# A change to a kernel

A Trainium2 kernel in Tile for eight cores. Each change is traced through the code before it is run; then its result is given, and at the end why.

## The reference

~~~python
import math
import jax, jax.numpy as jnp
from jax import lax
import numpy as np
D_MODEL = 1024
BATCH = 1
SEQ = 1024
DEPTH = 2
HEAD_DIM = 64
D_ATTN = D_MODEL // 2
ATTN_HEADS = D_ATTN // HEAD_DIM
Q_BLOCK = 128
D_CONV = D_MODEL // 4
CONV_K = 3
D_POOL = D_MODEL // 4
POOL_WINDOWS = (2, 4, 8, 16)
POOL_GROUPS = len(POOL_WINDOWS)
POOL_GROUP_DIM = D_POOL // POOL_GROUPS
POOL_OUT_DIM = D_MODEL // POOL_GROUPS
N_BRANCHES = 3
D_FF = -(-8 * D_MODEL // (3 * 256)) * 256
EPS = 1e-6
IN_SIZES = (D_ATTN, D_ATTN, D_ATTN, ATTN_HEADS, D_CONV, D_CONV, D_CONV, D_POOL, N_BRANCHES * D_MODEL)
D_IN = sum(IN_SIZES)
IN_SPLITS = tuple(int(v) for v in np.cumsum(IN_SIZES)[:-1])
kernel_name = "fox_conv_pool_gated_hybrid"
def rmsnorm(x, g):
    xf = x.astype(jnp.float32)
    y = xf * lax.rsqrt(jnp.mean(xf * xf, axis=-1, keepdims=True) + EPS)
    return (y * g.astype(jnp.float32)).astype(x.dtype)
def forgetting_attention(q, k, v, logf):
    S = q.shape[2]
    c = jnp.cumsum(logf, axis=-1)
    scale = HEAD_DIM ** -0.5
    outs = []
    for i in range(S // Q_BLOCK):
        q0, q1 = i * Q_BLOCK, (i + 1) * Q_BLOCK
        qb = q[:, :, q0:q1]
        kb = k[:, :, :q1]
        vb = v[:, :, :q1]
        logits = jnp.einsum('bhqd,bhkd->bhqk', qb, kb, preferred_element_type=jnp.float32) * scale
        logits = logits + (c[:, :, q0:q1, None] - c[:, :, None, :q1])
        causal = (q0 + jnp.arange(Q_BLOCK))[:, None] >= jnp.arange(q1)[None, :]
        logits = jnp.where(causal, logits, -jnp.inf)
        p = jax.nn.softmax(logits, axis=-1)
        outs.append(jnp.einsum('bhqk,bhkd->bhqd', p.astype(vb.dtype), vb))
    return jnp.concatenate(outs, axis=2)
def short_conv_mixer(u, b_gate, c_gate, w):
    S = u.shape[1]
    z = c_gate * u
    zp = jnp.pad(z, ((0, 0), (CONV_K - 1, 0), (0, 0)))
    conv = w[0] * zp[:, 0:S]
    for j in range(1, CONV_K):
        conv = conv + w[j] * zp[:, j:j + S]
    return b_gate * conv
def pooling_mixer(u, w_grp, scale):
    Bsz, S, _ = u.shape
    uf = u.astype(jnp.float32)
    cs = jnp.cumsum(uf, axis=1)
    t = jnp.arange(S, dtype=jnp.float32)
    groups = []
    for g, w in enumerate(POOL_WINDOWS):
        sl = slice(g * POOL_GROUP_DIM, (g + 1) * POOL_GROUP_DIM)
        csg = cs[:, :, sl]
        lagged = jnp.pad(csg[:, :S - w], ((0, 0), (w, 0), (0, 0)))
        counts = jnp.minimum(t + 1.0, float(w))[None, :, None]
        groups.append((csg - lagged) / counts - uf[:, :, sl])
    d = jnp.stack(groups, axis=2).astype(u.dtype)
    out = jnp.einsum('bsgc,gcd->bsgd', d, w_grp).reshape(Bsz, S, D_MODEL)
    return out * scale
def setup_float32(seed: int = 0) -> dict:
    key = jax.random.key(0)
    ks = jax.random.split(key, 16)
    nrm = lambda k, shape, fan_in: jax.random.normal(k, shape, jnp.float32) * (fan_in ** -0.5)
    return {
        "x": jax.random.normal(ks[0], (BATCH, SEQ, D_MODEL), jnp.float32),
        "norm_mix_g": 1.0 + 0.02 * jax.random.normal(ks[1], (DEPTH, D_MODEL), jnp.float32),
        "w_in": nrm(ks[2], (DEPTH, D_MODEL, D_IN), D_MODEL),
        "forget_b": jax.random.uniform(ks[3], (DEPTH, ATTN_HEADS), jnp.float32, 2.0, 5.0),
        "q_norm_g": 1.0 + 0.02 * jax.random.normal(ks[4], (DEPTH, HEAD_DIM), jnp.float32),
        "k_norm_g": 1.0 + 0.02 * jax.random.normal(ks[5], (DEPTH, HEAD_DIM), jnp.float32),
        "w_attn_out": nrm(ks[6], (DEPTH, D_ATTN, D_MODEL), D_ATTN),
        "conv_w": nrm(ks[7], (DEPTH, CONV_K, D_CONV), CONV_K),
        "w_conv_out": nrm(ks[8], (DEPTH, D_CONV, D_MODEL), D_CONV),
        "pool_w": nrm(ks[9], (DEPTH, POOL_GROUPS, POOL_GROUP_DIM, POOL_OUT_DIM), POOL_GROUP_DIM),
        "pool_scale": 1.0 + 0.1 * jax.random.normal(ks[10], (DEPTH, D_MODEL), jnp.float32),
        "w_o": nrm(ks[11], (DEPTH, D_MODEL, D_MODEL), D_MODEL),
        "norm_ffn_g": 1.0 + 0.02 * jax.random.normal(ks[12], (DEPTH, D_MODEL), jnp.float32),
        "w_ffn_in": nrm(ks[13], (DEPTH, D_MODEL, 2 * D_FF), D_MODEL),
        "w_ffn_out": nrm(ks[14], (DEPTH, D_FF, D_MODEL), D_FF),
    }
def reference_float32(x, norm_mix_g, w_in, forget_b, q_norm_g, k_norm_g, w_attn_out, conv_w,
              w_conv_out, pool_w, pool_scale, w_o, norm_ffn_g, w_ffn_in, w_ffn_out):
    Bsz, S, _ = x.shape
    def heads(t):
        return t.reshape(Bsz, S, ATTN_HEADS, HEAD_DIM).transpose(0, 2, 1, 3)
    for l in range(DEPTH):
        h = rmsnorm(x, norm_mix_g[l])
        proj = h @ w_in[l]
        q, k, v, f_logit, cx, cb, cc, px, gate_logit = jnp.split(proj, IN_SPLITS, axis=-1)
        qh = rmsnorm(heads(q), q_norm_g[l])
        kh = rmsnorm(heads(k), k_norm_g[l])
        vh = heads(v)
        logf = jax.nn.log_sigmoid((f_logit + forget_b[l]).astype(jnp.float32)).transpose(0, 2, 1)
        a = forgetting_attention(qh, kh, vh, logf).transpose(0, 2, 1, 3).reshape(Bsz, S, D_ATTN)
        y_attn = a @ w_attn_out[l]
        y_conv = short_conv_mixer(cx, cb, cc, conv_w[l]) @ w_conv_out[l]
        y_pool = pooling_mixer(px, pool_w[l], pool_scale[l])
        g = jax.nn.sigmoid(gate_logit).reshape(Bsz, S, N_BRANCHES, D_MODEL)
        merged = g[:, :, 0] * y_attn + g[:, :, 1] * y_conv + g[:, :, 2] * y_pool
        x = x + merged @ w_o[l]
        h = rmsnorm(x, norm_ffn_g[l])
        gt, up = jnp.split(h @ w_ffn_in[l], 2, axis=-1)
        x = x + (jax.nn.silu(gt) * up) @ w_ffn_out[l]
    return x
_drawn_inputs = setup_float32
def setup_float32(seed=0):
    import zlib
    import numpy as np
    out = dict(_drawn_inputs(seed))
    spreads = {}
    factors = {'q_norm_g': 8.0, 'k_norm_g': 8.0, 'norm_ffn_g': 3.173}
    for name, (base, spread) in spreads.items():
        noise = np.random.default_rng([zlib.crc32(name.encode()), seed]).standard_normal(out[name].shape)
        drawn = base * np.exp(spread * noise) if base else spread * noise
        out[name] = __import__('jax').numpy.asarray(drawn.astype(out[name].dtype))
    for name, factor in factors.items():
        out[name] = (out[name] * factor).astype(out[name].dtype)
    return out
def setup_inputs():
    return {k: jnp.asarray(v).astype(jnp.bfloat16) for k, v in setup_float32(0).items()}
def reference(**inputs):
    out = reference_float32(**{k: v.astype(jnp.float32) for k, v in inputs.items()})
    return jax.tree.map(lambda v: v.astype(jnp.bfloat16), out)
~~~

## The kernel

This version passes the check below. Parts that the changes do not touch are left out, as marked.

~~~python
import numpy as np
import ml_dtypes
from concourse import mybir
import concourse.bass as bass
BF = mybir.dt.bfloat16
F32 = mybir.dt.float32
FH = mybir.dt.float16
I32 = mybir.dt.int32
AF = mybir.ActivationFunctionType
ALU = mybir.AluOpType
AX = mybir.AxisListType
EPS = 1e-6
GROUPS = [list(range(8))]
def input_shard_spec():
    ax = ("core_a", "core_b", "hbm")
    return {
        "forget_b": (None, ax),
        "conv_w": (None, None, ax),
    }
def _consts():
    i = np.arange(128)
    ident = np.eye(128)
    triu = (i[:, None] <= i[None, :]).astype(np.float64)
    sh1 = (i[None, :] == i[:, None] + 1).astype(np.float64)
    sh2 = (i[None, :] == i[:, None] + 2).astype(np.float64)
    co1 = (i[None, :] == i[:, None] + 1 - 128).astype(np.float64)
    co2 = (i[None, :] == i[:, None] + 2 - 128).astype(np.float64)
    mask = np.where(i[None, :] > i[:, None], -1e30, 0.0)
    ones = np.ones((128, 128))
    base = np.concatenate([ident, triu, sh1, sh2, co1, co2, mask, ones], axis=1)
    bands = np.zeros((8, 128, 384))
    for core in range(8):
        w = (2, 4, 8, 16)[core // 2]
        d = i[None, :] - i[:, None]
        cur = np.where((d >= 0) & (d < w), 1.0 / w, 0.0) - ident
        dp = i[None, :] + 128 - i[:, None]
        prev = np.where((dp >= 0) & (dp < w), 1.0 / w, 0.0)
        cnt = np.minimum(i + 1, w)[None, :]
        first = np.where((d >= 0) & (d < w), 1.0 / cnt, 0.0) - ident
        bands[core] = np.concatenate([cur, prev, first], axis=1)
    return base.astype(ml_dtypes.bfloat16), bands.astype(ml_dtypes.bfloat16)
def kernel(tc, ins, outs):
    nc = tc.nc
    out = outs[0]
    base_np, bands_np = _consts()
    base_d = nc.inline_tensor(base_np, name="cbase")
    bands_d = nc.inline_tensor(bands_np, name="cbands")
    from collections import deque
    from contextlib import ExitStack
    es = ExitStack()
    W = es.enter_context(tc.sbuf_pool(name="w", bufs=1))
    P = es.enter_context(tc.sbuf_pool(name="p", bufs=1))
    PS = es.enter_context(tc.psum_pool(name="ps", bufs=1))
    pid = nc.sync.partition_id()
    dma = nc.sync.dma_start
    last_pe = [None]
    def matmul(*a, **k):
        last_pe[0] = nc.tensor.matmul(*a, **k)
        return last_pe[0]
    def transpose(*a):
        last_pe[0] = nc.tensor.transpose(*a)
        return last_pe[0]
    def bank(name, dt=F32):
        return PS.tile([128, 512 if dt == F32 else 1024], dt, name=name, tag="b", bufs=8)
    pend = deque()
    def after(inst, on):
        tc.add_manual_dep(inst.ins, on.ins.name,
                          mybir.DependencyInfo(mybir.DependencyClass.Sync, mybir.DependencyReason.DATA), reason="pace")
    budget = [-2.0]
    hold = [False]
    flying = []
    share = [0.9]
    def pace(us):
        if not pend:
            budget[0] = min(budget[0], 0.0)
            return
        budget[0] = min(budget[0] + us * share[0], 2.5)
        while pend and budget[0] >= pend[0][0] and not hold[0]:
            cost, fn, _ = pend.popleft()
            budget[0] -= cost
            i = fn()
            if last_pe[0] is not None:
                after(i, last_pe[0])
            if cost > 0.6:
                if len(flying) >= 2:
                    after(i, flying[-2])
                flying.append(i)
    def quiet(on):
        hold[0] = on
    late = {}
    def need(*key):
        while any(p[2] == key for p in pend):
            i = pend.popleft()[1]()
            if last_pe[0] is not None:
                after(i, last_pe[0])
        for fn in late.pop(key, []):
            i = fn()
            if last_pe[0] is not None:
                after(i, last_pe[0])
    def flush():
        while pend:
            pend.popleft()[1]()
    SU = W.tile([128, 24, 1024], BF, name="SU", tag="wfo")
    for i in range(4):
        dma(out=SU[:, i, :], in_=ins["x"][0, i * 128:(i + 1) * 128, :])
    X0 = SU[:, 10, :]
    CB = W.tile([128, 8, 128], BF, name="CB")
    cbv = base_d[:, :].rearrange("p (a b) -> p a b", a=8)
    nc.scalar.dma_start(out=CB[:, 0, :], in_=cbv[:, 0, :])
    ident, triu, sh1, sh2, co1, co2, maskn, ones = [CB[:, i, :] for i in range(8)]
    gvec = W.tile([128, 4, 8], BF, name="gvec")
    gvf = W.tile([128, 4, 8], F32, name="gvf")
    def load_g(i):
        src = ins["norm_mix_g" if i < 2 else "norm_ffn_g"][i % 2].rearrange("(k p) -> p k", p=128)
        late["g", i] = [lambda: nc.vector.tensor_copy(gvf[:, i, :], gvec[:, i, :])]
        return dma(out=gvec[:, i, :], in_=src)
    dma(out=gvec[:, 0, :], in_=ins["norm_mix_g"][0].rearrange("(k p) -> p k", p=128))
    wt = {}
    bands = W.tile([128, 3, 128], BF, name="bands")
    def load_weights(l, which):
        wi = ins["w_in"]
        def cols(off, n):
            return wi[l, :, bass.ds(pid * n + off, n)].rearrange("(k p) f -> p k f", p=128)
        def q(us, **kw):
            pend.append((us, lambda: dma(**kw), (which, l)))
        if which == "tok":
            t = W.tile([128, 8, 321], BF, name=f"wtok{l}", tag="wtok")
            sm = W.tile([128, 4], BF, name=f"sm{l}", tag="sm")
            cw = W.tile([128, 3, 32], BF, name=f"cw{l}", tag="cw")
            smf = W.tile([128, 2], F32, name=f"smf{l}", tag="smf")
            for j in range(3):
# ... lines 132 to 136 left out
            q(0.05, out=sm[64:128, 1:2], in_=ins["k_norm_g"][l].rearrange("(p o) -> p o", o=1))
            q(0.05, out=sm[:, 2:3], in_=ins["forget_b"][l:l + 1, :].broadcast_to([128, 1]))
            q(0.2, out=cw[:], in_=ins["conv_w"][l:l + 1].broadcast_to([128, 3, 32]))
            late["tok", l] = [
                lambda: nc.vector.scalar_tensor_tensor(out=smf[64:128, 0:1], in0=sm[64:128, 0:1], scalar=0.125,
# ... lines 142 to 144 left out
        elif which == "gate":
            t = W.tile([128, 3, 8, 128], BF, name=f"wg{l}", tag="wg")
# ... lines 147 to 149 left out
        elif which == "mix":
            pw = pwt[0:64]
            sc = W.tile([64, 1024], BF, name=f"psc{l}", tag="psc")
            cv = W.tile([128, 2, 1024], BF, name=f"wc{l}", tag="wc")
            a = W.tile([128, 4, 1024], BF, name=f"wa{l}", tag="wa")
            o = W.tile([128, 8, 1024], BF, name=f"wo{l}", tag="wo")
            pend.append((0.4, lambda: dma(out=pw, in_=ins["pool_w"][l].rearrange("g p f -> p g f")), ("pool", l)))
            pend.append((0.2, lambda: dma(out=sc[:], in_=ins["pool_scale"][l:l + 1, :].broadcast_to([64, 1024])), ("pool", l)))
            late["pool", l] = [lambda: nc.vector.tensor_tensor(
                out=pw, in0=pw, in1=sc[:].rearrange("p (g f) -> p g f", g=4), op=ALU.mult)]
# ... lines 160 to 167 left out
        elif which == "fi":
            t = W.tile([128, 8, 704], BF, name=f"wfi{l}", tag="wfi")
            def fcols(off, n):
                return ins["w_ffn_in"][l, :, bass.ds(pid * 352 + off, n)].rearrange("(k p) f -> p k f", p=128)
# ... lines 172 to 177 left out
        elif which == "fo":
            t = W.tile([128, 8, 3, 1024], BF, name=f"wfo{l}", tag="wfo")
# ... lines 180 to 183 left out
            for r in (0, 4):
                pend.append((1.7, lambda r=r: dma(out=t[0:96, r:r + 3, 2, :],
                                                  in_=src[r:r + 3, 256:352, :].rearrange("r p d -> p r d")), ("fo2", l)))
                pend.append((0.6, lambda r=r: dma(out=t[96:128, r:r + 3, 2, :],
                                                  in_=src[r + 3, 256:352, :].rearrange("(b p) d -> p b d", b=3)), ("fo2", l)))
            wt["fo", l] = t
    xT = [W.tile([128, 8, 64], F32, name=f"xT{c}") for c in range(2)]
    kaug = W.tile([98, 1024], FH, name="kaug")
    qaug = W.tile([98, 1024], FH, name="qaug")
    Tt = [W.tile([128, 4, 194], BF, name=f"T{c}") for c in range(2)]
    nc.gpsimd.memset(qaug[64:96, :], 0.0)
    nc.gpsimd.memset(qaug[64:66, :], 32.0)
    nc.gpsimd.memset(kaug[64:96, :], 0.0)
    nc.gpsimd.memset(kaug[96:98, :], -32.0)
    for c in range(2):
        nc.gpsimd.memset(Tt[c][:, :, 0:2], 1.0)
    pwt = W.tile([128, 4, 256], BF, name="pw")
    Dt = [W.tile([128, 4, 64], BF, name=f"Dk{c}") for c in range(2)]
    ct = W.tile([128, 4, 98], FH, name="ct")
    att = W.tile([128, 4, 128], BF, name="att")
    nc.vector.memset(ct[:], 0.0)
    nc.vector.memset(pwt[64:128], 0.0)
    for c in range(2):
        nc.vector.memset(Dt[c][64:128], 0.0)
    nc.vector.memset(att[:, :, 0:64], 0.0)
    idh = W.tile([128, 128], FH, name="idh")
    nc.vector.tensor_copy(idh[:], ident)
    actp = [W.tile([128, 3, 8, 64], BF, name=f"actp{c}") for c in range(2)]
    Zt = [W.tile([128, 5, 32], BF, name=f"Z{c}") for c in range(2)]
    nc.gpsimd.memset(Zt[0][:, 0, :], 0.0)
    opened = []
    def exchange(dst, src, stream, **pat):
        want = 1 if opened else 24
        opened.append(stream)
        with tc.collective(replica_groups=GROUPS, shared_outs=[dst], sems=want, stream=stream) as cc:
            recv = cc.sems[0]
            inc = cc.remote_dma_broadcast_einops(dst, src, remote_sem=recv, **pat)
            cc.wait_inc(recv, inc, acquire=[dst])
            return cc.last_trigger
    def allgather(dst, src, stream):
        return exchange(dst, src, stream, repeat="R p f -> S p R f")
    def alltoall(dst, src, stream):
        return exchange(dst, src, stream, rearrange="R p S f -> S p R f")
    hello = P.tile([128, 8, 8], BF, name="hello")
    hello_r = P.tile([128, 8, 8], BF, name="hello_r")
    nc.vector.memset(hello[:], 0.0)
    alltoall(hello_r[:], hello[:], "hello")
    hT, NS = {}, {}
    MAGIC = float(0x5F3759DF - 0x40000000 - 0x400000)
    def rsqrt_23(w, y, t):
        V = nc.vector
        V.tensor_scalar(out=y.bitcast(I32), in0=w.bitcast(I32), scalar1=-0.5, scalar2=MAGIC, op0=ALU.mult, op1=ALU.add)
        V.tensor_tensor(out=t, in0=y, in1=y, op=ALU.mult)
        V.tensor_tensor(out=t, in0=t, in1=w, op=ALU.mult)
        V.scalar_tensor_tensor(out=t, in0=t, scalar=5.0 / 3, in1=t, op0=ALU.add, op1=ALU.mult)
        V.scalar_tensor_tensor(out=y, in0=t, scalar=1.25, in1=y, op0=ALU.add, op1=ALU.mult)
    def gather_h(c, h, q):
        H = P.tile([128, 8, 256], FH, name="H", tag=f"H{c}{q}")
        allgather(H[:], h[:, q].rearrange("p t k -> p (t k)"), f"h{c}{q}")
        hT[c, q] = H[:].rearrange("p r (t k) -> p r k t", k=4)
    def hk(c, k):
        return hT[c, k // 4][:, :, k % 4, :]
    def update_norm(c, gi, pos, scale):
        x = xT[c]
        sq = P.tile([128, 8, 64], BF, name="sq", tag=f"sq{c}")
        xg = P.tile([128, 8, 64], F32, name="xg", tag=f"xg{c}")
        for hf in range(2):
            hs = slice(4 * hf, 4 * hf + 4)
            i = nc.vector.scalar_tensor_tensor(out=x[:, hs], in0=pos[hf][:, 0:256].rearrange("p (m t) -> p m t", m=4),
                                           scalar=scale, in1=x[:, hs], op0=ALU.mult, op1=ALU.add)
            nc.scalar.activation(sq[:, hs], x[:, hs], AF.Square)
        need("g", gi)
        for hf in range(2):
            hs = slice(4 * hf, 4 * hf + 4)
            j = nc.vector.tensor_tensor(out=xg[:, hs], in0=x[:, hs], in1=gvf[:, gi, hs].unsqueeze(2).broadcast_to([128, 4, 64]),
                                        op=ALU.mult)
            after(j, i)
        NS[c] = (sq, xg)
    def norm_rest(c):
        sq, xg = NS[c]
        ps = bank("nps")
        for k in range(8):
            matmul(ps[:, 0:64], ones, sq[:, k, :], start=(k == 0), stop=(k == 7))
        w = P.tile([128, 64], F32, name="nv", tag=f"nv{c}")
        y = P.tile([128, 64], F32, name="ny", tag=f"ny{c}")
        t = P.tile([128, 64], F32, name="nt", tag=f"nt{c}")
        nc.vector.tensor_scalar(out=w[:], in0=ps[:, 0:64], scalar1=-0.5 / 1024, scalar2=-0.5 * EPS,
                                op0=ALU.mult, op1=ALU.add)
        rsqrt_23(w[:], y[:], t[:])
        h = P.tile([128, 2, 64, 4], FH, name="h", tag=f"h{c}")
        for q in range(2):
            qs = slice(4 * q, 4 * q + 4)
            HI[0] = nc.vector.scalar_tensor_tensor(out=h[:, q].rearrange("p t k -> p k t"), in0=xg[:, qs], scalar=1.5,
                                           in1=y[:].unsqueeze(1).broadcast_to([128, 4, 64]), op0=ALU.mult, op1=ALU.mult)
            gather_h(c, h, q)
    RXg, RXp, Ut, QN = {}, {}, {}, {}
    QKt = {}
    QNI = [None]
    PT = {}
    def P_tile(c, l, t, part=None):
        wtok, smf = wt["tok", l], wt["smf", l]
        if t == 0 and part != 1:
            QKt[c] = (P.tile([128, 4, 128], F32, name="QK", tag=f"QK{c}"), P.tile([128, 4], F32, name="zf", tag=f"zf{c}"),
                      P.tile([128, 8], F32, name="ssq", tag=f"ssq{c}"))
        T = Tt[c]
# ... lines 289 to 298 left out
        if part != 1:
            nc.vector.tensor_copy(QK[:, t, :], ps[:, 0:128])
            jk = P.tile([128, 64], BF, name="jk", tag="jk", bufs=2)
            for a in range(2):
                nc.scalar.activation(jk[:], QK[:, t, a * 64:a * 64 + 64], AF.Square, accum_out=ssq[:, 2 * t + a:2 * t + a + 1])
        if part != 0:
            nc.vector.tensor_scalar(out=zf[:, t:t + 1], in0=ps[:, 320:321], scalar1=smf[:, 1:2], scalar2=None, op0=ALU.add)
            nc.scalar.activation(T[:, t, 2:194], ps[:, 128:320], AF.Copy)
        pace(1.43)
    def P_post(c, l, early=(), split=False):
        QK, zf, ssq = QKt[c]
        qk = QK[:].rearrange("p t (a d) -> p t a d", a=2)
        V = nc.vector
        az = P.tile([128, 8, 4], F32, name="az", tag=f"az{c}")
        rq = P.tile([128, 3, 8], F32, name="rq", tag=f"rq{c}")
        hl = P.tile([128, 2, 4], BF, name="hl", tag=f"hl{c}")
        cc = ct[:, :, 64:66]
        Ut[c, "c"] = (hl, cc)
        y, t = rq[:, 1, :], rq[:, 2, :]
        i = V.scalar_tensor_tensor(out=az[:, 0, :], in0=zf[:], scalar=-1.0, in1=zf[:], op0=ALU.mult, op1=ALU.max)
        i2 = V.tensor_scalar(out=rq[:, 0, :], in0=ssq[:], scalar1=-0.5 / 64, scalar2=-0.5 * EPS, op0=ALU.mult, op1=ALU.add)
        for j in early:
# ... lines 321 to 325 left out
        def second(fence=None):
# ... lines 327 to 355 left out
            def third():
                V.tensor_copy(hl[:, 0, :], y0)
                qn = P.tile([128, 8, 64], FH, name="qn", tag=f"qn{c}")
                QNI[0] = V.tensor_tensor(out=qn[:].rearrange("p (t a) d -> p t a d", a=2), in0=qk,
                                         in1=y.rearrange("p (t a) -> p t a", a=2).unsqueeze(3).broadcast_to([128, 4, 2, 64]),
                                         op=ALU.mult)
                V.tensor_tensor(out=hl[:, 1, :], in0=y0, in1=hl[:, 0, :], op=ALU.subtract)
                QN[c] = qn
# ... lines 364 to 369 left out
    GP = {}
    def G_conv(c, l, early=()):
        T = Tt[c]
        cw = wt["cw", l]
        Z = Zt[c]
        ZJ = P.tile([128, 3, 5, 32], BF, name="ZJ", tag=f"ZJ{c}")
        Ut[c, "z"] = ZJ
        def first():
            if c == 1:
                nc.vector.tensor_copy(Z[:, 0, :], Zt[0][:, 4, :])
            i = nc.vector.tensor_tensor(out=Z[:, 1:5, :], in0=T[:, :, 66:98], in1=T[:, :, 130:162], op=ALU.mult)
            for j in early:
                after(i, j)
        def tap(j):
            nc.vector.tensor_tensor(out=ZJ[:, j], in0=Z[:], in1=cw[:, j, :].unsqueeze(1).broadcast_to([128, 5, 32]),
                                    op=ALU.mult)
        return [first] + [lambda j=j: tap(j) for j in range(3)]
    HI = [None]
    def run_mid(mid, k, at):
        if isinstance(mid, dict):
            if k in mid:
                mid[k]()
        elif k == at and mid is not None:
            mid()
    def gate(c, l, b, mid=None, at=4, first=False):
        if b == 0:
            GP[c] = P.tile([128, 8, 3, 64], BF, name="gp", tag=f"gp{c}")
        gp = GP[c]
        if True:
            need("gate", l)
            ps = bank("pg")
# ... lines 401 to 408 left out
        if b == 2:
            RXg[c] = P.tile([128, 8, 3, 64], BF, name="RXg", tag=f"RX{c}")
            alltoall(RXg[c][:].rearrange("p r j t -> p r (j t)"), gp[:].rearrange("p r j t -> p r (j t)"), f"g{c}")
    def G_small(c, l, mid=None):
        T = Tt[c]
        ZJ = Ut[c, "z"]
# ... lines 415 to 417 left out
        pc = bank("pc")
        terms = [(pc[:, 0:4], triu, hl[:, i, :]) for i in range(2)]
        for t in range(3):
            for i in range(2):
                terms.append((pc[:, t + 1:4], ones, hl[:, i, t:t + 1].broadcast_to([128, 3 - t])))
        if c == 1:
            hla = Ut[0, "c"][0]
            for t in range(4):
                for i in range(2):
                    terms.append((pc[:, 0:4], ones, hla[:, i, t:t + 1].broadcast_to([128, 4])))
        for i, (o, m, r_) in enumerate(terms):
            matmul(o, m, r_, start=(i == 0), stop=(i == len(terms) - 1))
        if mid is not None:
            mid()
        pt = bank("pqk", FH)
        qn = QN[c]
        for t in range(4):
            transpose(pt[:, t * 128:(t + 1) * 128], qn[:, 2 * t:2 * t + 2, :].rearrange("p a d -> p (a d)"), idh[:])
        def conv():
            pz = bank("pz")[:, 0:128]
            terms = [(ident, 2, 1), (sh1, 1, 1), (co1, 1, 0), (sh2, 0, 1), (co2, 0, 0)]
            for i, (m, j, o) in enumerate(terms):
                matmul(pz, m, ZJ[:, j, o:o + 4, :].rearrange("p t d -> p (t d)"), start=(i == 0), stop=(i == 4))
            Ut[c] = U = P.tile([128, 4, 32], BF, name="U", tag=f"U{c}")
            nc.vector.tensor_tensor(out=U[:], in0=pz.rearrange("p (t d) -> p t d", t=4), in1=T[:, :, 98:130], op=ALU.mult)
        if mid is None:
            conv()
        pace(1.2)
        nc.scalar.activation(qaug[0:64, sl], pt[0:64, 0:512], AF.Copy)
        nc.vector.tensor_scalar(out=cc[:, :, 0], in0=pc[:, 0:4], scalar1=1.0 / 32, scalar2=None, op0=ALU.mult)
        nc.vector.scalar_tensor_tensor(out=cc[:, :, 1], in0=pc[:, 0:4], scalar=1.0 / 32, in1=cc[:, :, 0],
                                       op0=ALU.mult, op1=ALU.subtract)
        nc.vector.tensor_scalar(out=kaug[0:64, sl], in0=pt[64:128, 0:512], scalar1=smf[64:128, 0:1], scalar2=None,
                                op0=ALU.mult)
        return conv
    def G_pr(c):
        pr = bank("pr")
        for t in range(4):
            matmul(pr[0:66, t * 128:(t + 1) * 128], ct[:, t, 0:66], idh[:], start=True, stop=True)
        nc.scalar.activation(kaug[64:66, c * 512:(c + 1) * 512], pr[64:66, :], AF.Copy)
    TS, PP, MX, PAY = {}, {}, {}, {}
    MHI = [None]
    def T_S(c, t, first=None):
        np_ = c + 1
        if t == 0:
            MX[c] = P.tile([128, 4, 2], F32, name="mx", tag=f"mx{c}")
        mx = MX[c]
        g = c * 4 + t
        for i in range(np_):
            n = (t + 1) * 128 if i == c else 512
            S = bank("S")
            last = i == c
            matmul(S[:, 0:n], qaug[0:66, g * 128:(g + 1) * 128], kaug[0:66, 512 * i:512 * i + n], start=True, stop=not last)
            if last:
                matmul(S[:, n - 128:n], ident, maskn, start=False, stop=True)
            red = nc.vector.reduce_max(mx[:, t, i:i + 1], S[:, 0:n], axis=AX.X)
            if first is not None:
                after(red, first)
        pace(0.5)
        if t < 3:
            return
        if c == 1:
            nc.vector.tensor_tensor(out=mx[:, :, 0], in0=mx[:, :, 0], in1=mx[:, :, 1], op=ALU.max)
        mh = ct[:, :, 96:98]
        nc.vector.tensor_scalar(out=mh[:, :, 0], in0=mx[:, :, 0], scalar1=1.0 / 32, scalar2=None, op0=ALU.mult)
        MHI[0] = nc.vector.scalar_tensor_tensor(out=mh[:, :, 1], in0=mx[:, :, 0], scalar=1.0 / 32, in1=mh[:, :, 0],
                                                op0=ALU.mult, op1=ALU.subtract)
    MT = [None]
    def T_mT(c, vector=False):
        sl = slice(c * 512, (c + 1) * 512)
        pm = bank("pm")
        for t in range(4):
            matmul(pm[0:98, t * 128:(t + 1) * 128], ct[:, t, :], idh[:], start=True, stop=True)
        if vector:
            nc.vector.tensor_copy(qaug[96:98, sl], pm[96:98, :])
        else:
            MT[0] = nc.scalar.activation(qaug[96:98, sl], pm[96:98, :], AF.Copy)
    def T_ST(c, blocks):
        if blocks[0] == 0:
            TS[c] = P.tile([128, 8, 512], FH, name="EB", tag="EB")
        EB = TS[c]
        for b in blocks:
            q0 = max(0, b - 4 * c) * 128
            S = bank("ST")
            diag = b >= 4 * c
            matmul(S[:, q0:512], kaug[:, b * 128:(b + 1) * 128], qaug[:, c * 512 + q0:c * 512 + 512],
                   start=True, stop=not diag)
            if diag:
                matmul(S[:, q0:q0 + 128], maskn, ident, start=False, stop=True)
            nc.scalar.activation(EB[:, b, q0:512], S[:, q0:512], AF.Exp)
            pace(0.4)
    def T_side(c):
        T, U = Tt[c], Ut[c]
        pp = bank("pside")
        for t in range(4):
            g = c * 4 + t
            ts = slice(t * 128, (t + 1) * 128)
            matmul(pp[0:32, ts], U[:, t, :], ident, start=True, stop=True)
            if g == 0:
                matmul(pp[32:64, ts], T[:, 0, 162:194], bands[:, 2, :], start=True, stop=True)
            else:
                pv = Tt[(g - 1) // 4][:, (g - 1) % 4, 162:194]
                matmul(pp[32:64, ts], T[:, t, 162:194], bands[:, 0, :], start=True, stop=False)
                matmul(pp[32:64, ts], pv, bands[:, 1, :], start=False, stop=True)
        PAY[c] = pa = P.tile([128, 8, 64], BF, name="pa", tag=f"pa{c}")
        RXp[c] = P.tile([128, 8, 64], BF, name="RXp", tag=f"RXp{c}")
        nc.scalar.activation(pa[0:64], pp[0:64].rearrange("p (s t) -> p s t", s=8), AF.Copy)
        alltoall(RXp[c][0:64], pa[0:64], f"q{c}")
    def T_pv(c, tiles):
        if tiles[0] == 0:
            PP[c] = (bank("ppay"), P.tile([128, 4], F32, name="rs", tag=f"rs{c}"),
                     att[:, :, 64:128])
        pp, rs, at = PP[c]
        EB = TS[c]
        for t in tiles:
            g = c * 4 + t
            for b in range(g + 1):
                matmul(pp[:, t * 65:t * 65 + 65], EB[:, b, t * 128:(t + 1) * 128], Tt[b // 4][:, b % 4, 1:66],
                       start=(t == tiles[0] and b == 0), stop=(t == tiles[-1] and b == g))
        a, n = tiles[0], len(tiles)
        pv = pp[:, a * 65:(a + n) * 65].rearrange("p (t d) -> p t d", t=n)
        nc.vector.reciprocal(rs[:, a:a + n], pv[:, :, 0])
        nc.vector.tensor_tensor(out=at[:, a:a + n, :], in0=pv[:, :, 1:65],
                                in1=rs[:, a:a + n].unsqueeze(2).broadcast_to([128, n, 64]), op=ALU.mult)
    def T_out(c, half=False):
        pp = bank("pat")
        a = 64 if half else 0
        for t in range(4):
            matmul(pp[a:128, t * 128:(t + 1) * 128], att[:, t, a:128], ident, start=True, stop=True)
        pa = PAY[c]
        nc.scalar.activation(pa[64:128], pp[64:128].rearrange("p (s t) -> p s t", s=8), AF.Copy)
        alltoall(RXp[c][64:128], pa[64:128], f"p{c}")
    MS = {}
    LD = {}
    def M_load(c, l):
        need("pool", l)
        RP = RXp[c]
        Uk = P.tile([128, 2, 64], BF, name="Uk", tag=f"Uk{c}")
        Dk = Dt[c]
        nc.vector.tensor_copy(Dk[0:32], RP[32:64, 0::2, :])
        nc.vector.tensor_copy(Dk[32:64], RP[32:64, 1::2, :])
        for r in range(4):
            last = nc.vector.tensor_copy(Uk[32 * r:32 * r + 32], RP[0:32, r::4, :])
        LD[c] = (Uk, Dk)
        return last
    def M_yload(c):
        RP = RXp[c]
        Ak = P.tile([128, 4, 64], BF, name="Ak", tag=f"Ak{c}")
        nc.vector.tensor_copy(Ak[0:64], RP[64:128, 0::2, :])
        last = nc.vector.tensor_copy(Ak[64:128], RP[64:128, 1::2, :])
        LD[c, "a"] = Ak
        return last
    def M_c(c, l, first=None, between=None):
        need("mix", l)
        RG = RXg[c]
# ... lines 573 to 575 left out
        for hf in range(2):
            ycp = bank("ycp")
            for mm_ in range(4):
                m = hf * 4 + mm_
                o = slice(64 + mm_ * 128, 128 + mm_ * 128)
                matmul(ycp[:, o], wt["p", l][:, m // 2, (m % 2) * 128:(m % 2) * 128 + 128], Dk[:, m // 2, :],
                       start=True, stop=True)
            for mm_ in range(4):
                m = hf * 4 + mm_
# ... lines 585 to 588 left out
            m2 = P.tile([128, 4, 2, 64], BF, name="m2", tag="m2", bufs=2)
            i = nc.vector.scalar_tensor_tensor(out=m2[:], in0=RG[:, hs, 1:3, :], scalar=1.0,
                                               in1=ycp[:].rearrange("p (m b t) -> p m b t", b=2, m=4),
                                               op0=ALU.add, op1=ALU.mult)
            if first is not None:
                after(i, first)
                first = None
            m2s.append(m2)
            pace(0.5)
            if between is not None and hf == 0:
                between()
        MS[c][0].extend(m2s)
        return i
    MYL = [None]
    def M_y(c, l):
        RG = RXg[c]
        Ak = LD[c, "a"]
        mss = []
        for hf in range(2):
            m2 = MS[c][0][hf]
            ms = P.tile([128, 4, 64], BF, name="ms", tag=f"mg{hf}")
            nc.vector.tensor_tensor(out=ms[:], in0=m2[:, :, 0], in1=m2[:, :, 1], op=ALU.add)
            mss.append(ms)
        for hf in range(2):
# ... lines 613 to 619 left out
            m0 = P.tile([128, 4, 64], BF, name="m0", tag="m0", bufs=2)
# ... lines 621 to 623 left out
            mg = P.tile([128, 4, 64], BF, name="mh", tag=f"mf{hf}")
# ... lines 625 to 627 left out
    def M_o(c, l):
        mgs = MS[c][1]
        pos = [bank("po0"), bank("po1")]
        for hf in range(2):
            for m in range(8):
                for k in range(4):
                    matmul(pos[m // 4][:, (m % 4) * 64:(m % 4) * 64 + 64],
                           wt["o", l][:, hf * 4 + k, m * 128:(m + 1) * 128], mgs[hf][:, k, :],
                           start=(hf == 0 and k == 0 and m % 4 == 0),
                           stop=(hf == 1 and k == 3 and m % 4 == 3))
        update_norm(c, 2 + l, pos, 0.5)
        pace(2.1)
    RF, FINS = {}, {}
    FB = {}
    def F_first(c, l, mid=None):
        need("fi", l)
        w = wt["fi", l]
        pss = [bank("pgt"), bank("pup")]
        for q in range(2):
            for h in range(2):
                for k in range(4 * q, 4 * q + 4):
                    matmul(pss[h][:], w[:, k, 384 * h:384 * h + 128], hk(c, k), start=(k == 0), stop=(k == 7))
                    run_mid(mid, 8 * q + 4 * h + k % 4, None)
                pace(1.05)
        F_half(c, l, 0, 0, ps=pss[0])
        F_half(c, l, 0, 1, ps=pss[1])
    def F_half(c, l, j, h, mid=None, at=5, first=None, ps=None):
        n = 128 if j < 2 else 96
        ap = actp[c][:, j]
        def up(p, s_, ps_):
            rows, cs = p
            nc.vector.scalar_tensor_tensor(out=ap[rows, cs], in0=s_.rearrange("p (s t) -> p s t", t=64), scalar=0.5,
                                           in1=ps_.rearrange("p (s t) -> p s t", t=64), op0=ALU.mult, op1=ALU.mult)
        need("fi", l)
        w = wt["fi", l]
        done = ps is not None
        if not done:
            ps = bank("pup" if h else "pgt")
        for k in range(0 if done else 8):
            st = dict(start=(k == 0), stop=(k == 7))
            if h == 0:
                matmul(ps[:], w[:, k, j * 128:j * 128 + 128], hk(c, k), **st)
            elif j < 2:
                matmul(ps[:], w[:, k, 384 + j * 128:512 + j * 128], hk(c, k), **st)
            else:
                for q in range(2):
                    matmul(ps[q * 64:q * 64 + 64, 0:256], w[:, k, 640:704], hk(c, k)[:, 4 * q:4 * q + 4, :], **st)
            run_mid(mid, k, at)
        if not done:
            pace(1.05 if h and j == 2 else 2.1)
        if h == 0:
            th = P.tile([128, 512], BF, name="th", tag="th", bufs=2)
            i = nc.scalar.activation(th[0:n], ps[0:n], AF.Tanh, scale=0.5)
            if done and MT[0] is not None:
                after(i, MT[0])
            s = P.tile([128, 512], F32, name="s", tag="s", bufs=2)
            i = nc.vector.scalar_tensor_tensor(out=s[0:n], in0=th[0:n], scalar=1.0, in1=ps[0:n], op0=ALU.add, op1=ALU.mult)
            if first is not None:
                after(i, first[0])
            FB[c] = s
# ... lines 688 to 691 left out
        if j < 2:
            up((slice(0, 128), slice(0, 8)), s[:], ps[:])
        else:
            for q in range(2):
                up((slice(0, 64), slice(4 * q, 4 * q + 4)), s[0:64, 256 * q:256 * q + 256], ps[q * 64:q * 64 + 64, 0:256])
        RF[c, j] = P.tile([128, 8, 64], BF, name="RF", tag=f"RF{c}{j}")
        alltoall(RF[c, j][0:n], ap[0:n], f"f{c}{j}")
    OB = {}
    PK = [None]
    def pack_rows(c):
        R2 = RF[c, 2]
        for b in range(3):
            PK[0] = nc.scalar.activation(R2[96:128, b::4, :], R2[32 * b:32 * b + 32, 3::4, :], AF.Copy)
            after(PK[0], last_pe[0])
    def O_last(c, j, p, rs, mid=None, at=3):
# ... lines 707 to 709 left out
        if j == 0:
            for i in range(2):
                for h in range(2):
                    matmul(pf[h * 64:h * 64 + 64, i * 128:i * 128 + 128], XB[c][:, 4 * h + 2 * p + i, :],
                           ident, start=(i == 0), stop=False)
        for r in rs:
            for h in range(2):
                f0 = h * 512 + p * 256
                matmul(pf[h * 64:h * 64 + 64, 0:256], RF[c, j][:, r, :], wt["fo", 1][:, r, j, f0:f0 + 256],
                       start=False, stop=(j == 2 and r == 6))
            run_mid(mid, 10 * p + r, at)
        pace(1.05)
        if j == 2 and c == 1:
            final_send(c, p)
    def O_part(c, l, j, mid=None, at=3):
        if j == 0:
            OB[c] = [bank("pf0"), bank("pf1")]
        pfs = OB[c]
        need("fo" if j < 2 else "fo2", l)
        if j == 0:
            pack_rows(c)
        rs = range(8) if j < 2 else (0, 1, 2, 4, 5, 6)
        if l == 1:
            O_last(c, j, 0, rs, mid, at)
# ... lines 734 to 744 left out
            update_norm(c, 1, pfs, 1.0)
    XB = {}
    def split_x(c):
        XB[c] = xb = P.tile([128, 8, 64], BF, name="xb", tag=f"xg{c}")
        after(nc.scalar.activation(xb[:], xT[c][:], AF.Copy), PK[0] if c == 1 else MHI[0])
    def final_send(c, p):
        pf = OB[c][p]
        fo = P.tile([128, 256], BF, name="fo", tag=f"fo{c}{p}")
        i = nc.vector.tensor_copy(fo[:, 0:128], pf[:, 0:128])
        k = nc.scalar.activation(fo[:, 128:256], pf[:, 128:256], AF.Copy)
        if c == 0:
            after(i, last_pe[0])
            after(k, last_pe[0])
        FIN = P.tile([128, 8, 256], BF, name="FIN", tag=f"H{c}{p}")
        allgather(FIN[:], fo[:], f"h{c}{p}")
        for h in range(2):
            eng = nc.sync if h == 0 or c == 0 else nc.scalar
            f0 = h * 512 + p * 256
            eng.dma_start(out=out[0, c * 512:(c + 1) * 512, f0:f0 + 256].rearrange("(r t) f -> t r f", t=64),
                          in_=FIN[h * 64:h * 64 + 64])
    load_weights(0, "tok")
    flush()
    for c in range(2):
        dma(out=X0[c * 64:(c + 1) * 64, :], in_=ins["x"][0, bass.ds(pid * 64 + c * 512, 64), :])
    dma(out=CB[:, 1:8, :], in_=cbv[:, 1:8, :])
    load_weights(0, "gate")
    flush()
    dma(out=bands[:], in_=bands_d[bass.ds(pid, 1), :, :].rearrange("o p (a b) -> p (o a) b", a=3))
    ss = P.tile([128, 5, 4], F32, name="ss", tag="ss")
    def rstd(a, n):
        w = ss[:, a:a + n, 1]
        nc.vector.tensor_scalar(out=w, in0=ss[:, a:a + n, 0], scalar1=-0.5 / 1024, scalar2=-0.5 * EPS,
                                op0=ALU.mult, op1=ALU.add)
        rsqrt_23(w, ss[:, a:a + n, 2], ss[:, a:a + n, 3])
    def diag(i):
        dg = P.tile([128, 128], FH, name="dg", tag="dg", bufs=4)
        nc.vector.tensor_scalar(out=dg[:], in0=ident, scalar1=ss[:, i, 2:3], scalar2=1.5, op0=ALU.mult, op1=ALU.mult)
        return dg
    def in_order(*engines):
        return tc.manual_schedule(engines=set(engines))
    warm = bank("warm")
    for i in range(17):
        matmul(warm[0:98, 0:392], ct[:, 0, :], ct[:].rearrange("p a b -> p (a b)"), start=True, stop=True)
    DVE = mybir.EngineType.DVE
    ACT = mybir.EngineType.Activation
    dgs = []
    for q in range(2):
        HA = P.tile([128, 8, 256], FH, name="H", tag=f"H0{q}")
        hT[0, q] = HA[:].rearrange("p r (t k) -> p r k t", k=4)
    with in_order(DVE):
        for i in range(4):
            if i == 1:
                nc.vector.tensor_tensor_reduce(SU[:, 11, :], SU[:, i, :], SU[:, i, :], 1.0, 0.0, ALU.mult, ALU.add, ss[:, i, 0:1])
            else:
                nc.scalar.activation(SU[:, 9, :], SU[:, i, :], AF.Square, accum_out=ss[:, i, 0:1])
            if i % 2:
                rstd(i - 1, 2)
                dgs += [diag(i - 1), diag(i)]
            if i == 1:
                nc.vector.tensor_copy(gvf[:, 0, :], gvec[:, 0, :])
        for i in range(4):
            for q in range(2):
                ptn = bank("ptn")
                pv = ptn[:].rearrange("p (r k t) -> p r k t", r=2, k=4)
                for k in range(4):
                    matmul(pv[:, :, k, :], SU[:, i, (4 * q + k) * 128:(4 * q + k + 1) * 128], dgs[i][:], start=True, stop=True)
                dst = hT[0, q][:, 2 * i:2 * i + 2, :, :]
                if q:
                    nc.vector.tensor_tensor(out=dst, in0=pv, op=ALU.mult,
                                            in1=gvf[:, 0, 4:8].unsqueeze(1).unsqueeze(3).broadcast_to([128, 2, 4, 64]))
                else:
                    for k in range(4):
                        nc.scalar.activation(dst[:, :, k, :], pv[:, :, k, :], AF.Copy, scale=gvf[:, 0, k:k + 1])
    def start_B():
        rstd(4, 1)
        dg = diag(4)
        ptn = bank("ptnB")
        for k in range(8):
            matmul(ptn[:, k * 64:(k + 1) * 64], X0[:, k * 128:(k + 1) * 128], dg[:, 64:128], start=True, stop=True)
        h = P.tile([128, 2, 64, 4], FH, name="h", tag="h1")
        for q in range(2):
            qs = slice(4 * q, 4 * q + 4)
            i = nc.vector.tensor_tensor(out=h[:, q].rearrange("p t k -> p k t"), in0=ptn[:].rearrange("p (k t) -> p k t", k=8)[:, qs],
                                        in1=gvec[:, 0, qs].unsqueeze(2).broadcast_to([128, 4, 64]), op=ALU.mult)
            after(QNI[0], i)
            gather_h(1, h, q)
        pt0 = bank("px0", BF)
        for k in range(8):
            transpose(pt0[:, k * 128:(k + 1) * 128], X0[:, k * 128:(k + 1) * 128], ident)
        for c in range(2):
            nc.scalar.activation(xT[c][:], pt0[:].rearrange("p (k t) -> p k t", k=8)[:, :, c * 64:(c + 1) * 64], AF.Copy)
    A, B = 0, 1
    for i in range(1, 4):
        pend.append((0.45, lambda i=i: load_g(i), ("g", i)))
    load_weights(0, "mix")
    load_weights(0, "fi")
    load_weights(0, "fo")
    def back_half(l):
        if l == 0:
            gate(B, l, 2, mid={2: lambda: norm_rest(A), 5: lambda: G_pr(B)}, first=True)
        else:
            gate(B, l, 2, mid={1: lambda: G_pr(B), 4: lambda: T_side(B)}, first=True)
        if l == 0:
            load_weights(1, "tok")
# ... lines 849 to 851 left out
        if l == 0:
            T_side(B)
        quiet(False)
        F_first(A, l, mid={11: lambda: T_mT(B)})
        T_ST(B, range(4))
        if l == 1:
            split_x(A)
        F_half(A, l, 1, 0, mid=lambda: T_ST(B, range(4, 8)), at=1)
        quiet(True)
        F_half(A, l, 1, 1, mid=lambda: T_pv(B, range(4)), at=3)
        T_out(B)
        ld = M_load(B, l)
        M_c(B, l, first=ld)
        quiet(False)
        M_yload(B)
        F_half(A, l, 2, 0, first=MYL, mid=lambda: M_y(B, l), at=7)
        quiet(True)
        F_half(A, l, 2, 1)
        M_o(B, l)
        O_part(A, l, 0, mid={10 if l else 3: lambda: norm_rest(B)})
        if l == 0:
            load_weights(1, "mix")
        O_part(A, l, 1)
        quiet(False)
        O_part(A, l, 2)
    sched = tc.manual_schedule(engines={mybir.EngineType.PE})
# ... lines 878 to 885 left out
    def start_B_quiet():
        start_B()
        quiet(True)
# ... lines 889 to 976 left out
~~~

## The check

Each version is built for the chip and then run in the instruction-level simulator with its race detector on. The run must end, and the outputs must be finite and agree with the reference within bounds. A version can fail by a data race, a semaphore race, a deadlock, NaN or inf, wrong values, a read of memory that it has not written, or a refusal by the build. The simulator fills memory that was never written with NaN and refuses most reads of bytes that still belong to an earlier tile. Tile gives a tile its slot at its first write; tiles of one tag take their slots in the order in which the code first writes them, while other ready work may be reordered; a deadlock over slots is found when the kernel is built. The race detector takes semaphore waits and drains, with what follows from them, as order. Queue order serves between TensorE's matmuls and transposes, except in the row-tile case below; on another engine it does not order a compute instruction's write after an earlier compute instruction's read, whatever the distance. It also counts as data races, when nothing orders them, two engines on one PSUM bank and 32-partition quadrant, reads included; two matmuls from different row tiles of one tiling mode into one bank and quadrant; and two Pool instructions in which different Q7 cores both read or both write the same 16 partitions, the cores being counted from each operand's start partition. A wait on an engine's compute instruction covers its earlier compute instructions. Most reads of SBUF or PSUM bytes last written under another tensor's name are refused, padding included.

## Change 1, to the kernel above

~~~diff
--- before.py
+++ after.py
@@ -25,9 +25,8 @@
     sh2 = (i[None, :] == i[:, None] + 2).astype(np.float64)
     co1 = (i[None, :] == i[:, None] + 1 - 128).astype(np.float64)
     co2 = (i[None, :] == i[:, None] + 2 - 128).astype(np.float64)
-    mask = np.where(i[None, :] > i[:, None], -1e30, 0.0)
     ones = np.ones((128, 128))
-    base = np.concatenate([ident, triu, sh1, sh2, co1, co2, mask, ones], axis=1)
+    base = np.concatenate([ident, triu, sh1, sh2, co1, co2, ones], axis=1)
     bands = np.zeros((8, 128, 384))
     for core in range(8):
         w = (2, 4, 8, 16)[core // 2]
@@ -104,10 +103,10 @@
     for i in range(4):
         dma(out=SU[:, i, :], in_=ins["x"][0, i * 128:(i + 1) * 128, :])
     X0 = SU[:, 10, :]
-    CB = W.tile([128, 8, 128], BF, name="CB")
-    cbv = base_d[:, :].rearrange("p (a b) -> p a b", a=8)
+    CB = W.tile([128, 7, 128], BF, name="CB")
+    cbv = base_d[:, :].rearrange("p (a b) -> p a b", a=7)
     nc.scalar.dma_start(out=CB[:, 0, :], in_=cbv[:, 0, :])
-    ident, triu, sh1, sh2, co1, co2, maskn, ones = [CB[:, i, :] for i in range(8)]
+    ident, triu, sh1, sh2, co1, co2, ones = [CB[:, i, :] for i in range(7)]
     gvec = W.tile([128, 4, 8], BF, name="gvec")
     gvf = W.tile([128, 4, 8], F32, name="gvf")
     def load_g(i):
@@ -206,6 +205,14 @@
     for c in range(2):
         nc.vector.memset(Dt[c][64:128], 0.0)
     nc.vector.memset(att[:, :, 0:64], 0.0)
+    mrow = W.tile([128, 512], BF, name="mrow")
+    nc.gpsimd.memset(mrow[:], 0.0)
+    nc.gpsimd.affine_select(out=mrow[:, 384:512], in_=mrow[:, 384:512], pattern=[[-1, 128]], compare_op=ALU.is_ge,
+                            fill=-1e30, base=0, channel_multiplier=1)
+    mcap = W.tile([128, 128], BF, name="mcap")
+    nc.gpsimd.memset(mcap[:], 3e38)
+    nc.gpsimd.affine_select(out=mcap[:], in_=mcap[:], pattern=[[1, 128]], compare_op=ALU.is_ge,
+                            fill=-1e30, base=0, channel_multiplier=-1)
     idh = W.tile([128, 128], FH, name="idh")
     nc.vector.tensor_copy(idh[:], ident)
     actp = [W.tile([128, 3, 8, 64], BF, name=f"actp{c}") for c in range(2)]
@@ -467,10 +474,12 @@
             n = (t + 1) * 128 if i == c else 512
             S = bank("S")
             last = i == c
-            matmul(S[:, 0:n], qaug[0:66, g * 128:(g + 1) * 128], kaug[0:66, 512 * i:512 * i + n], start=True, stop=not last)
+            matmul(S[:, 0:n], qaug[0:66, g * 128:(g + 1) * 128], kaug[0:66, 512 * i:512 * i + n], start=True, stop=True)
             if last:
-                matmul(S[:, n - 128:n], ident, maskn, start=False, stop=True)
-            red = nc.vector.reduce_max(mx[:, t, i:i + 1], S[:, 0:n], axis=AX.X)
+                red = nc.vector.tensor_tensor_reduce(S[:, 0:n], S[:, 0:n], mrow[:, 512 - n:512], 1.0, -3e38,
+                                                     ALU.add, ALU.max, mx[:, t, i:i + 1])
+            else:
+                red = nc.vector.reduce_max(mx[:, t, i:i + 1], S[:, 0:n], axis=AX.X)
             if first is not None:
                 after(red, first)
         pace(0.5)
@@ -499,11 +508,9 @@
         for b in blocks:
             q0 = max(0, b - 4 * c) * 128
             S = bank("ST")
-            diag = b >= 4 * c
-            matmul(S[:, q0:512], kaug[:, b * 128:(b + 1) * 128], qaug[:, c * 512 + q0:c * 512 + 512],
-                   start=True, stop=not diag)
-            if diag:
-                matmul(S[:, q0:q0 + 128], maskn, ident, start=False, stop=True)
+            matmul(S[:, q0:512], kaug[:, b * 128:(b + 1) * 128], qaug[:, c * 512 + q0:c * 512 + 512], start=True, stop=True)
+            if b >= 4 * c:
+                nc.vector.tensor_tensor(out=S[:, q0:q0 + 128], in0=S[:, q0:q0 + 128], in1=mcap[:], op=ALU.min)
             nc.scalar.activation(EB[:, b, q0:512], S[:, q0:512], AF.Exp)
             pace(0.4)
     def T_side(c):
@@ -763,10 +770,12 @@
             eng.dma_start(out=out[0, c * 512:(c + 1) * 512, f0:f0 + 256].rearrange("(r t) f -> t r f", t=64),
                           in_=FIN[h * 64:h * 64 + 64])
     load_weights(0, "tok")
-    flush()
+    for _ in range(5):
+        pend.popleft()[1]()
     for c in range(2):
         dma(out=X0[c * 64:(c + 1) * 64, :], in_=ins["x"][0, bass.ds(pid * 64 + c * 512, 64), :])
-    dma(out=CB[:, 1:8, :], in_=cbv[:, 1:8, :])
+    flush()
+    dma(out=CB[:, 1:7, :], in_=cbv[:, 1:7, :])
     load_weights(0, "gate")
     flush()
     dma(out=bands[:], in_=bands_d[bass.ds(pid, 1), :, :].rearrange("o p (a b) -> p (o a) b", a=3))
~~~

### Trace

1. Hunks in order.
 - `_consts`: the base drops the mask, 8 blocks to 7, 1024 columns to 896.
 - `CB`: [128,8,128] to [128,7,128]; `ones` moves from index 7 to 6; `maskn` goes.
 - New W tiles: `mrow` [128,512] and `mcap` [128,128], bf16, filled by Pool.
 - `T_S`: the second matmul goes; the diagonal piece uses `tensor_tensor_reduce` in place on PSUM, tag "b".
 - `T_ST`: the second matmul goes; a Vector min on `S[:, q0:q0 + 128]` stands before the Exp.
 - Load order: five weight DMAs, then X0, then the rest; `CB[:, 1:7, :]`.

2. Constants. The list ident, triu, sh1, sh2, co1, co2, ones has 7 entries of 128 columns, matching `a=7` and `range(7)`. The two DMAs write index 0 and indices 1 to 6, so each block that is named is written. No printed use of `maskn` remains. Lines of G_small, P_post and others are left out, so a use there cannot be excluded.

3. Which triangle does `mrow` hold? The select keeps where 0 + p - j >= 0 and fills -1e30 where j > p. In `T_S` rows are queries and columns keys. The old product `ident` with `maskn` gave `maskn[q,k]`, -1e30 for k > q: the same. Slices at c = 0: t=0 has n=128 and takes `mrow[:, 384:512]`, the triangle; t=1 has n=256 and takes 256:512, 128 zeros then the triangle; t=3 has n=512 and takes all of it. At c=1, i=0 the plain `reduce_max` runs and i=1 takes the triangle. The shapes agree.

4. `mcap` keeps 3e38 where j - p >= 0 and puts -1e30 where p > j. In `T_ST` rows are keys, columns queries; the old `matmul(.., maskn, ident)` gave `maskn[j,p]`, masked for p > j. They agree. 3e38 lies under the bf16 maximum, so the cap is finite. For c=0, b=0 q0 is 0; b=3 gives q0=384 and columns 384:512. For c=1, b=0..3 are unmasked, and b=7 gives 384 again. min(S, -1e30) is at most -1e30, and the Exp gives 0.

5. Is the reduce call legal? The earlier call has the order out, in0, in1, scale, scalar, op0, op1, accumulator; the new call follows it: 1.0, -3e38, add, max, `mx[:, t, i:i+1]`. One tensor input lies in PSUM and `mrow` in SBUF, within the Trainium skill's limit of one PSUM tensor input per Vector instruction. The PSUM output is fp32, a 4-byte dtype. `mx` is F32, so no low-precision accumulator arises. Its start -3e38 lies below every masked sum. The min has the same operand placement. Neither has two SBUF inputs, so the quadrant hang rule does not apply.

6. Does the in-place write collide in PSUM? `S` has PE write, then Vector read and write, then (in `T_ST`) ScalarE read. These are overlapping accesses of one tile, so the generated dependencies give PE to Vector to ScalarE. The next tile in that slot waits for the release, which covers all accessors. The Exp reads columns q0:512, partly matmul bytes and partly min bytes, and depends on both. The Vector write does not change the accumulation bits; the next matmul in that bank has `start=True`, which clears them.

7. What waits went with the removed matmuls? The old second matmul made reduce and Exp wait on it; now they wait on the first, or on the min. `last_pe` becomes the single matmul, issued earlier in the same PE order, and serves only pacing. `red` is assigned in both branches before `after(red, first)`.

8. Can the longer chain deadlock over the 8 banks? In `F_half(A, l, 1, 0, mid=...)` blocks 4 to 7 of B run inside an open group: one bank is held by it, and each `S` frees after matmul, min, Exp. The min needs only its matmul and `mcap`, written at the start. No added edge points forward, so no printed cycle appears.

9. Pool. Each memset covers its tile before the select reads it. All four instructions start at partition 0, so core k touches 16k..16k+15 in memset and select alike; dependent pairs are on the same core. Their bytes are disjoint from those of the `kaug`, `qaug` and `Tt` memsets. All bytes of both tiles are written under their own names before Vector reads them.

10. Load order. `load_weights(0, "tok")` queues three printed entries after a loop of three whose body is left out; popping five needs at least five. Three loop entries plus three give at least six. All destinations differ from X0, and consumers depend on the writes, so a changed order does not change data.

11. Space. Growth is 1024 + 256 - 256 = 1024 bytes per partition. Before the change, W, small tiles included, comes to about 128,960 bytes: 49,152 wfo, 16,384 wo, 11,264 wfi, 8,192 wa, 6,144 each wg and actp, 5,152 wtok, and the rest. P comes to about 82,660: 16,384 for the H tags, 8,192 EB, 6,144 each gp, RX, RF and th with s, and the rest. Together about 211,600; after, about 212,640, against about 212,800. Is it over? On the printed tiles it fits with fewer than 200 bytes left. A tile in left-out lines could change this, but none is printed, and the verdict does not rest on one.

12. Weighing. Triangles, operand rules, orders and first writes hold. The riskiest new access is the in-place Vector min on PSUM between PE and ScalarE; `nc.scalar.activation(EB[:, b, q0:512], S[:, q0:512], AF.Exp)` reads the same tile after it and so waits. The remaining doubt is the narrow SBUF margin, which would show as a build refusal. The forecast is a pass.

Verdict before the run: it passes the check (chance of passing: 70 in 100).

### Result

The version passed the check.

## Why change 1 passed

A near version produced NaN or inf:

~~~text
concourse.bass_interp.WorkerFailure: Worker process crashed during simulation: 1 (exit code 1), 2 (exit code 1), 3 (exit code 1), 4 (exit code 1), 5 (exit code 1), 6 (exit code 1), 7 (exit code 1), 8 (exit code 1)
Worker 1 raised bass_rust.NonfiniteError: dt.float32@ST_653_set:[[512, 128], [1, 512]]_acted has 48 nonfinite elements, 0.0732421875%
(The other workers' errors are in this exception's `raised`, and on stderr.)
~~~

From that version to this one:

~~~diff
--- before.py
+++ after.py
@@ -210,8 +210,8 @@
     nc.gpsimd.affine_select(out=mrow[:, 384:512], in_=mrow[:, 384:512], pattern=[[-1, 128]], compare_op=ALU.is_ge,
                             fill=-1e30, base=0, channel_multiplier=1)
-    mcap = W.tile([128, 128], FH, name="mcap")
-    nc.gpsimd.memset(mcap[:], 60000.0)
+    mcap = W.tile([128, 128], BF, name="mcap")
+    nc.gpsimd.memset(mcap[:], 3e38)
     nc.gpsimd.affine_select(out=mcap[:], in_=mcap[:], pattern=[[1, 128]], compare_op=ALU.is_ge,
-                            fill=0.0, base=0, channel_multiplier=-1)
+                            fill=-1e30, base=0, channel_multiplier=-1)
     idh = W.tile([128, 128], FH, name="idh")
     nc.vector.tensor_copy(idh[:], ident)
@@ -510,12 +510,8 @@
             S = bank("ST")
             matmul(S[:, q0:512], kaug[:, b * 128:(b + 1) * 128], qaug[:, c * 512 + q0:c * 512 + 512], start=True, stop=True)
+            if b >= 4 * c:
+                nc.vector.tensor_tensor(out=S[:, q0:q0 + 128], in0=S[:, q0:q0 + 128], in1=mcap[:], op=ALU.min)
             nc.scalar.activation(EB[:, b, q0:512], S[:, q0:512], AF.Exp)
             pace(0.4)
-            if b == 4 * c + 2:
-                flat = EB[:].rearrange("p b q -> p (b q)")[:, 2048 * c:2048 * c + 1920]
-                dg = flat.rearrange("p (b q) -> p b q", q=640)[:, :, 0:128]
-                nc.vector.tensor_tensor(out=dg, in0=dg, in1=mcap[:].unsqueeze(1).broadcast_to([128, 3, 128]), op=ALU.min)
-            elif b == 4 * c + 3:
-                nc.vector.tensor_tensor(out=EB[:, b, 384:512], in0=EB[:, b, 384:512], in1=mcap[:], op=ALU.min)
     def T_side(c):
         T, U = Tt[c], Ut[c]
@@ -775,7 +771,9 @@
                           in_=FIN[h * 64:h * 64 + 64])
     load_weights(0, "tok")
-    flush()
+    for _ in range(5):
+        pend.popleft()[1]()
     for c in range(2):
         dma(out=X0[c * 64:(c + 1) * 64, :], in_=ins["x"][0, bass.ds(pid * 64 + c * 512, 64), :])
+    flush()
     dma(out=CB[:, 1:7, :], in_=cbv[:, 1:7, :])
     load_weights(0, "gate")
~~~

In `T_ST` the mask must act before the exponential. The row maximum carried through `qaug[96:98]` covers only allowed keys: `mrow` adds -1e30 to later keys before the max. Nothing therefore bounds the logits of later keys in a diagonal block. The place most easily broken is that triangle, and the line that keeps it right is the min with `mcap` on `S[:, q0:q0 + 128]`, written before `AF.Exp`. A masked logit becomes at most -1e30 and its exponential 0; allowed logits pass under 3e38.

The near version differs there: it applied Exp to the unmasked `S` and only afterwards took a min on `EB` with 60000.0 and 0.0. Its message names an fp32 `ST` tile, `acted`, with 48 nonfinite elements of 128 × 512 = 65,536, or 0.0732421875%. A 512-column read means `q0` is 0, so a block with b = 4c is likely, blocks before it being wholly allowed. The repair's min changes only the masked logits, since allowed ones lie under 3e38, and with it the run passed; so the nonfinite results came from masked logits, whose exponential overflowed. The message gives no values. The later min could not help, since the activation's own result is checked.

The deciding rule, finite results at the activation, comes from the message; the order of min and Exp comes from the code. Whether the late min would give right values on a chip was not run.

The trace in hindsight. The forecast was right. Step 4 decided it, by showing that the capped logits reach Exp at or below -1e30 and give 0; step 6 added that Exp depends on the min. The recount of step 11 gives 128,960 + 82,656 = 211,616 bytes, then 212,640 after a growth of 1,024, which leaves fewer than 200 of about 212,800 on the printed tiles; the pass settles that space doubt for the build. Step 10's "Three loop entries" rested on a loop body that is left out; the run shows that popping five entries works. Step 2's doubt over hidden uses of `maskn` is settled as well.

To carry over. When a causal mask moves from a matmul to another instruction, check that it still acts before the exponential if the subtracted maximum covers only allowed keys; a min on the exponential's output comes too late for a check of that output.
